# A change to a kernel

A Trainium2 kernel in Tile for eight cores. Each change is traced through the code before it is run; then its result is given, and at the end why.

## The inputs

From the reference program:

~~~python
D_MODEL = 1024
BATCH = 1
SEQ = 256
DEPTH = 2
ATT_HEADS = 8
ATT_KV_HEADS = 2
HEAD_DIM = 64
WINDOW = 128
ATT_BLOCK = 128
ATT_WIDTH = ATT_HEADS * HEAD_DIM
KV_WIDTH = ATT_KV_HEADS * HEAD_DIM
CONV_WIDTH = 512
CONV_K = 3
POOL_SIZES = (2, 4, 8, 16)
POOL_GROUP = 128
POOL_WIDTH = 512
SGU_GROUPS = 4
SGU_CHUNK = 128
SGU_WIDTH = 512
SGU_GROUP = SGU_WIDTH // SGU_GROUPS
N_BRANCH = 4
BRANCH_WIDTH = 512
IN_COLS = ATT_WIDTH + 2 * KV_WIDTH + 3 * CONV_WIDTH + POOL_WIDTH + 2 * SGU_WIDTH + N_BRANCH * D_MODEL
FFN_HIDDEN = 2816
N_EXPERTS = 8
TOP_K = 2
N_DENSE = (DEPTH + 1) // 2
N_MOE = DEPTH // 2
RMS_EPS = 1e-6
NEG_INF = -1e30
kernel_name = "hybrid_gated_multimixer_moe_trunk"
_drawn_inputs = setup_float32
def setup_float32(seed: int = 0) -> dict:
    key = jax.random.key(0)
    ks = jax.random.split(key, 24)
    nrm = lambda k, shape, scale: jax.random.normal(k, shape, jnp.float32) * scale
    gain = lambda k, shape: 1.0 + 0.05 * jax.random.normal(k, shape, jnp.float32)
    return {
        "x": nrm(ks[0], (BATCH, SEQ, D_MODEL), 1.0),
        "ln_mix_g": gain(ks[1], (DEPTH, D_MODEL)),
        "w_in": nrm(ks[2], (DEPTH, D_MODEL, IN_COLS), D_MODEL ** -0.5),
        "attn_sinks": nrm(ks[3], (DEPTH, ATT_HEADS), 1.0),
        "conv_w": nrm(ks[4], (DEPTH, CONV_K, CONV_WIDTH), CONV_K ** -0.5),
        "pool_w": nrm(ks[5], (DEPTH, len(POOL_SIZES), POOL_GROUP, POOL_GROUP), POOL_GROUP ** -0.5),
        "pool_scale": gain(ks[6], (DEPTH, POOL_WIDTH)),
        "sgu_w": nrm(ks[7], (DEPTH, SGU_GROUPS, SGU_CHUNK, SGU_CHUNK), SGU_CHUNK ** -0.5),
        "sgu_b": gain(ks[8], (DEPTH, SGU_GROUPS, SGU_CHUNK)),
        "w_branch": nrm(ks[9], (DEPTH, N_BRANCH, BRANCH_WIDTH, D_MODEL), BRANCH_WIDTH ** -0.5),
        "w_out": nrm(ks[10], (DEPTH, D_MODEL, D_MODEL), D_MODEL ** -0.5),
        "ln_ffn_g": gain(ks[11], (DEPTH, D_MODEL)),
        "dense_w_gate": nrm(ks[12], (N_DENSE, D_MODEL, FFN_HIDDEN), D_MODEL ** -0.5),
        "dense_w_up": nrm(ks[13], (N_DENSE, D_MODEL, FFN_HIDDEN), D_MODEL ** -0.5),
        "dense_w_down": nrm(ks[14], (N_DENSE, FFN_HIDDEN, D_MODEL), FFN_HIDDEN ** -0.5),
        "router_w": nrm(ks[15], (N_MOE, D_MODEL, N_EXPERTS), D_MODEL ** -0.5),
        "router_b": nrm(ks[16], (N_MOE, N_EXPERTS), 0.01),
        "moe_w_gate": nrm(ks[17], (N_MOE, N_EXPERTS, D_MODEL, FFN_HIDDEN), D_MODEL ** -0.5),
        "moe_w_up": nrm(ks[18], (N_MOE, N_EXPERTS, D_MODEL, FFN_HIDDEN), D_MODEL ** -0.5),
        "moe_w_down": nrm(ks[19], (N_MOE, N_EXPERTS, FFN_HIDDEN, D_MODEL), FFN_HIDDEN ** -0.5),
        "ln_final_g": gain(ks[20], (D_MODEL,)),
    }
def setup_float32(seed=0):
    import zlib
    import numpy as np
    out = dict(_drawn_inputs(seed))
    spreads = {}
    factors = {'attn_sinks': 2.871, 'router_b': 6.418}
    for name, (base, spread) in spreads.items():
        noise = np.random.default_rng([zlib.crc32(name.encode()), seed]).standard_normal(out[name].shape)
        drawn = base * np.exp(spread * noise) if base else spread * noise
        out[name] = __import__('jax').numpy.asarray(drawn.astype(out[name].dtype))
    for name, factor in factors.items():
        out[name] = (out[name] * factor).astype(out[name].dtype)
    return out
def setup_inputs():
    return {k: jnp.asarray(v).astype(jnp.bfloat16) for k, v in setup_float32(0).items()}
~~~

## The kernel

This version passes the check below. Parts that the changes do not touch are left out, as marked.

~~~python
import ml_dtypes
import numpy as np
import concourse.bass as bass
from concourse import mybir
F32 = mybir.dt.float32
BF = mybir.dt.bfloat16
ALU = mybir.AluOpType
ACTF = mybir.ActivationFunctionType
AX = mybir.AxisListType
D = 1024
S = 256
IN_COLS = 7936
COL_Q, COL_K, COL_V, COL_C, COL_P, COL_U, COL_SV, COL_G = 0, 512, 640, 768, 2304, 2816, 3328, 3840
# ... lines 14 to 20 stand in the diff
def input_shard_spec():
    return {
        "attn_sinks": (None, ALL),
        "conv_w": (None, None, ALL),
        "pool_w": (None, PAIR, None, "hbm"),
# ... lines 26 to 32 stand in the diff
        "dense_w_up": (None, None, ALL),
        "dense_w_down": (None, ALL, None),
        "moe_w_gate": (None, ALL, None, None),
        "moe_w_up": (None, ALL, None, None),
        "moe_w_down": (None, ALL, None, None),
    }
def _tables():
    p = np.arange(128)[:, None]
    f = np.arange(128)[None, :]
    ident = (p == f).astype(np.float32)
    neg = -1e30
    m_prev = np.where(f > p, 0.0, neg)
    m_cur = np.where(f <= p, 0.0, neg)
# ... lines 46 to 53 stand in the diff
    for w in (2, 4, 8, 16):
        cnt = np.minimum(t + 1, w)
# ... lines 56 to 62 stand in the diff
def kernel(tc, ins, outs):
    nc = tc.nc
    out = outs[0]
    pe, dve, act, pool_e, sp = nc.tensor, nc.vector, nc.scalar, nc.gpsimd, nc.sync
    pid = sp.partition_id()
    tab_np, bands_np, f32_np, sel_np = _tables()
    tab_d = nc.inline_tensor(tab_np, name="tab_c")
    bands_d = nc.inline_tensor(bands_np, name="bands_c")
    f32_d = nc.inline_tensor(f32_np, name="f32_c")
    sel_d = nc.inline_tensor(sel_np, name="sel_c")
# ... lines 73 to 75 left out
    with es:
        cst = es.enter_context(tc.sbuf_pool(name="cst", bufs=1))
        exch = es.enter_context(tc.sbuf_pool(name="exch", bufs=1))
        wts = es.enter_context(tc.sbuf_pool(name="wts", bufs=1))
        wk = es.enter_context(tc.sbuf_pool(name="wk", bufs=1))
        wk2 = es.enter_context(tc.sbuf_pool(name="wk2", bufs=2))
        ps = es.enter_context(tc.psum_pool(name="ps", bufs=1))
        cnt = [0]
        def T(pool, shape, dt=BF, name=None, tag=None, **kw):
            cnt[0] += 1
            nm = f"{name}_{cnt[0]}"
            return pool.tile(shape, dt, name=nm, tag=tag or nm, **kw)
        def mm(dt=F32, shape=None):
# ... lines 89 to 102 stand in the diff
        cc = es.enter_context(tc.collective(replica_groups=[list(range(8))],
                                            shared_outs=[r_br[:], r_mg[:], r_x[:], r_st[:], r_a2a[:]], sems=NSEM))
        nsem = [0]
        es.enter_context(tc.manual_schedule(engines={ET.PE, ET.DVE, ET.Activation, ET.Pool, ET.SP}))
        def send(dst, src, kind):
            sem = cc.sems[nsem[0]]
            nsem[0] += 1
            n = cc.remote_dma_broadcast_einops(dst, src, remote_sem=sem, **kind)
            return sem, n, dst
        def land(tok):
            cc.wait_inc(tok[0], tok[1], acquire=[tok[2]])
        SYNC = mybir.DependencyInfo(mybir.DependencyClass.Sync, mybir.DependencyReason.DATA)
        def load(out_, in_, gate=None):
            i = sp.dma_start(out=out_, in_=in_)
            if gate is not None:
                tc.add_manual_dep(i.ins, gate.ins.name, SYNC, reason="load order")
        def mul(out_, a, b):
            return dve.tensor_tensor(out=out_, in0=a, in1=b, op=ALU.mult)
        XT = 45056 + 19 * 4096
# ... lines 122 to 137 stand in the diff
            pass
        def mix_tiles():
# ... lines 140 to 147 stand in the diff
            src = ins["w_in"][l].rearrange("(k p) c -> p k c", p=128)
            def cols(dst, off, n):
                load(dst, src[:, :, bass.ds(off, n)], gate)
            cols(w.w1[:, :, 0:64], pid * 64 + COL_Q, 64)
            cols(w.w1[:, :, 128:192], (pid // 4) * 64 + COL_K, 64)
            cols(w.w1[:, :, 64:128], pid * 64 + COL_C, 64)
            cols(w.w1[:, :, 192:256], pid * 64 + (COL_C + 512), 64)
            cols(w.w2[:, :, 0:64], (pid // 4) * 64 + COL_V, 64)
            cols(w.w2[:, :, 64:192], (pid // 2) * 128 + COL_P, 128)
# ... lines 157 to 207 stand in the diff
        pool_e.memset(mhalf[:], -0.5)
        zpad = T(cst, [128, 258], name="zpad")
        pool_e.memset(zpad[:], 0.0)
        scrap = T(ps, [128, 512], F32, name="scrap", tag="scrap")
        def warm(n, after=None):
            for _ in range(n):
# ... lines 214 to 219 stand in the diff
            junk = T(wts, [128, D], name="junk", offset=XT + b * 2048)
            act.activation(junk[:], xin[:, b], ACTF.Square, accum_out=ssq[:, b:b + 1])
        for k in range(0, 8, 2):
            tp = mm(BF, [128, 1024])
            for kk in range(2):
                for b in range(2):
                    pe.transpose(tp[:, kk * 256 + b * 128:kk * 256 + b * 128 + 128],
                                 xin[:, b, (k + kk) * 128:(k + kk + 1) * 128], ident)
            for kk in range(2):
                if kk:
                    act.activation(x0g[:, k + kk], tp[:, kk * 256:kk * 256 + 256], ACTF.Copy,
                                   scale=gmixf[:, k + kk:k + kk + 1])
                else:
                    dve.tensor_scalar(out=x0g[:, k + kk], in0=tp[:, kk * 256:kk * 256 + 256],
                                      scalar1=gmixf[:, k + kk:k + kk + 1], scalar2=None, op0=ALU.mult)
        def make_rstd(ssq_ap, out_=None):
            r = out_ if out_ is not None else T(wk2, [128, 2], F32, name="rstd", tag="rstd")
# ... lines 237 to 248 left out
        def ssq_landed():
            s_ = T(wk2, [128, 2], F32, name="ssx", tag="ssx")
            dve.tensor_reduce(out=s_[:], in_=r_st[:].rearrange("p r b -> p b r"), axis=AX.X, op=ALU.add)
            return s_
        xres = T(cst, [128, 256], F32, name="xres")
        xresg = T(cst, [128, 256], F32, name="xresg")
        gowf = T(cst, [128, 4], F32, name="gowf")
        hgow = T(cst, [128, 4], F32, name="hgow")
        snkn = T(cst, [128, 2], F32, name="snkn")
        snkf = T(cst, [128, 2], F32, name="snkf")
        plsf = T(cst, [64, 2], F32, name="plsf")
        rbf = T(cst, [128, 8], F32, name="rbf")
        cvf = T(cst, [128, 2, 3], F32, name="cvf")
        diag = []
        wsT = []
        def layer_consts():
            dve.tensor_copy(snkf[:], snk[:])
# ... lines 266 to 302 stand in the diff
                for k in range(8):
                    pe.matmul(p[:, 0:256], lhsT=w.w1[:, k, i * 128:i * 128 + 128], rhs=xg[:, k, :],
                              start=(k == 0), stop=(k == 7))
                return p
            def vproj(b):
                p = mm()
                for k in range(8):
                    pe.matmul(p[:, 0:256], lhsT=xg[:, k, b * 128:b * 128 + 128], rhs=w.w2[:, k, :],
                              start=(k == 0), stop=(k == 7))
                return p
            if tok is None:
                rstd = make_rstd(ssq[:])
                rbc = make_rbc(rstd)
# ... lines 316 to 318 left out
            else:
                land(tok[0])
                land(tok[1])
                rstd = make_rstd(ssq_landed()[:])
                p1 = proj(0)
                p2 = proj(1)
                rbc = make_rbc(rstd)
            t1 = T(wk, [128, 256], name="t1", tag="t31")
# ... lines 327 to 333 stand in the diff
            sc = sm()
            pe.matmul(sc[:, 0:384], lhsT=ident, rhs=amask, start=True, stop=False)
            pe.matmul(sc[:, 0:128], lhsT=t1[0:64, 0:128], rhs=t2[0:64, 0:128], start=False, stop=False)
            pe.matmul(sc[:, 128:384], lhsT=t1[0:64, 128:256], rhs=t2[0:64, 0:256], start=False, stop=True)
            act.activation(vps[:, 0], pv0[:, 0:256], ACTF.Copy, scale=rstd[:, 0:1])
            mx = T(wk2, [128, 2], F32, name="mx", tag="mx")
            dve.reduce_max(out=mx[:, 0:1], in_=sc[:, 0:128], axis=AX.X)
            dve.reduce_max(out=mx[:, 1:2], in_=sc[:, 128:384], axis=AX.X)
            nm = T(wk2, [128, 2], F32, name="nm", tag="nm")
            dve.tensor_scalar(out=nm[:], in0=mx[:], scalar1=-0.125, scalar2=snkn[:, l:l + 1], op0=ALU.mult, op1=ALU.min)
            pr = T(wk, [128, 384], name="pr", tag="pr")
            sums = T(wk2, [128, 2], F32, name="sums", tag="sums")
            se = T(wk2, [128, 2], F32, name="se", tag="se")
            act.activation(pr[:, 0:128], sc[:, 0:128], ACTF.Exp, bias=nm[:, 0:1], scale=0.125, accum_out=sums[:, 0:1])
            act.activation(pr[:, 128:384], sc[:, 128:384], ACTF.Exp, bias=nm[:, 1:2], scale=0.125,
                           accum_out=sums[:, 1:2])
            act.activation(se[:], nm[:], ACTF.Exp, bias=snkf[:, l:l + 1], scale=1.0)
# ... lines 351 to 357 left out
            dve.tensor_scalar(out=prn[:, 128:384], in0=pr[:, 128:384], scalar1=sums[:, 1:2], scalar2=None,
                              op0=ALU.mult)
            act.activation(vps[:, 1], pv1[:, 0:256], ACTF.Copy, scale=rstd[:, 1:2])
            pool_e.tensor_tensor(out=zpad[64:128, 2:258], in0=t2[64:128], in1=t3[64:128], op=ALU.mult)
            pp = mm()
            pe.matmul(pp[:, 0:128], lhsT=vps[:, 0, 64:192], rhs=bands[:, 0:128], start=True, stop=True)
            pe.matmul(pp[:, 128:256], lhsT=vps[:, 0, 64:192], rhs=bands[:, 128:256], start=True, stop=False)
            tpp = sm(BF, [128, 1024])
            for i in range(3):
                pe.transpose(tpp[:, i * 128:i * 128 + 128], prn[:, i * 128:i * 128 + 128], ident)
            pT = T(wk, [128, 384], name="pT", tag="pT")
            act.copy(pT[:], tpp[:, 0:384])
            pe.matmul(pp[:, 128:256], lhsT=vps[:, 1, 64:192], rhs=bands[:, 256:384], start=False, stop=True)
            pl = T(wk, [128, 256], name="pl", tag="pl")
            dve.tensor_copy(pl[:], pp[:, 0:256])
            sg = mm()
# ... lines 374 to 380 stand in the diff
                pe.matmul(cp[64:128, 0:256], lhsT=diag[l][64:128, j], rhs=zpad[64:128, j:j + 256],
                          start=(j == 0), stop=(j == 2))
            o = sm()
            pe.matmul(o[0:64, 0:128], lhsT=vps[:, 0, 0:64], rhs=pT[:, 0:128], start=True, stop=True)
            pe.matmul(o[0:64, 128:256], lhsT=vps[:, 0, 0:64], rhs=pT[:, 128:256], start=True, stop=False)
# ... lines 386 to 436 stand in the diff
            return xs, tx, ts, gate
        wfg = T(wts, [128, 8, FH], name="wfg", offset=W_FFN)
        wfu = T(wts, [128, 8, FH], name="wfu", offset=W_FFN + 5632)
        wfd = T(wts, [128, 3, D], name="wfd", offset=W_FFN + 11264)
        def load_ffn_gu(gate):
            load(wfg[:], ins["dense_w_gate"][0].rearrange("(k p) c -> p k c", p=128), gate)
            load(wfu[:], ins["dense_w_up"][0].rearrange("(k p) c -> p k c", p=128), gate)
        def load_ffn_d(gate):
            load(wfd[:, 0:2], ins["dense_w_down"][0, 0:256].rearrange("(k p) c -> p k c", p=128), gate)
            load(wfd[0:96, 2], ins["dense_w_down"][0, 256:352], gate)
        ORDER = [6, 7, 8, 9, 10, 0, 1, 2, 3, 4, 5]
        wgu, wdn = {}, {}
        def load_gu(c, gate=None):
            pair = []
            for q, nm_ in enumerate(("moe_w_gate", "moe_w_up")):
                t = T(wts, [128, 8, 256], name="wgu", offset=WGU + (c * 2 + q) * 4096)
                load(t[:], ins[nm_][0, 0].rearrange("(k p) c -> p k c", p=128)[:, :, c * 256:c * 256 + 256], gate)
                pair.append(t)
            wgu[c] = pair
        def load_dn(c, gate=None):
            t = T(wts, [128, 2, D], name="wdn", offset=c * 4096)
            load(t[:], ins["moe_w_down"][0, 0, c * 256:c * 256 + 256].rearrange("(k p) c -> p k c", p=128), gate)
# ... lines 459 to 532 stand in the diff
            pe.transpose(tpx[:, b * 128:b * 128 + 128], xres[:, b * 128:b * 128 + 128], identf)
        dve.tensor_copy(xrt[:].rearrange("p b d -> p (b d)"), tpx[:, 0:256])
        land(tx)
        lgp = sm()
        for b in range(2):
            for k in range(8):
                pe.matmul(lgp[:, b * 8:b * 8 + 8], lhsT=r_x[:, k, b * 128:b * 128 + 128], rhs=rw[:, k],
                          start=(k == 0), stop=(k == 7))
# ... lines 541 to 550 stand in the diff
        ixf = T(wk, [128, 2, 2], F32, name="ixf")
        msk = T(wk, [128, 2, 8], name="msk")
        oh = T(wk, [128, 2, 8], F32, name="oh")
        cmb = T(wk, [128, 2, 8], F32, name="cmb")
        for b in range(2):
            dve.scalar_tensor_tensor(out=lg[:, b], in0=lgp[:, b * 8:b * 8 + 8], scalar=rstd[:, b:b + 1], in1=rbf[:],
                                     op0=ALU.mult, op1=ALU.add)
# ... lines 558 to 560 left out
            dve.max_index(out=ix[:, b], in_max=m8[:, b], in_values=lg[:, b])
        dve.tensor_copy(ixf[:], ix[:, :, 0:2])
        for b in range(2):
            dve.tensor_scalar(out=oh[:, b], in0=iota[:, 0:8], scalar1=ixf[:, b, 0:1], scalar2=None, op0=ALU.is_equal)
        for b in range(2):
            dve.scalar_tensor_tensor(out=msk[:, b], in0=iota[:, 0:8], scalar=ixf[:, b, 1:2], in1=oh[:, b],
                                     op0=ALU.is_equal, op1=ALU.add)
# ... lines 568 to 578 stand in the diff
            dve.scalar_tensor_tensor(out=posw[:, b], in0=pos[:, b * 8:b * 8 + 8], scalar=1.0, in1=sel[:], op0=ALU.mult,
                                     op1=ALU.mult, accum_out=po[:, b:b + 1])
        def gather_rows(c0, n):
            it = iotm[:, c0:c0 + n]
            pb = T(wk, [128, 2, n], name="pb", tag="pb")
            for b in range(2):
                dve.tensor_scalar(out=pb[:, b], in0=it, scalar1=po[:, b:b + 1], scalar2=None, op0=ALU.is_equal)
            hg = T(wk, [128, 8, n], name="hg", tag="hg")
            for k0 in (0, 4):
                q = mm()
                for k in range(4):
                    for b in range(2):
                        pe.matmul(q[:, k * n:k * n + n], lhsT=hn[:, b, k0 + k], rhs=pb[:, b], start=(b == 0),
                                  stop=(b == 1))
                if k0:
                    act.copy(hg[:, 4:8].rearrange("p k n -> p (k n)"), q[:, 0:4 * n])
# ... lines 595 to 598 left out
        def weights_of_combine():
# ... lines 600 to 607 left out
            act.activation(ew[:], dm[:], ACTF.Exp)
            w1t = T(wk, [128, 2], F32, name="w1t")
            dve.tensor_scalar(out=w1t[:], in0=ew[:], scalar1=2.0, scalar2=2.0, op0=ALU.mult, op1=ALU.add)
            dve.reciprocal(out=w1t[:], in_=w1t[:])
            mul(ew[:], ew[:], w1t[:])
            for b in range(2):
                dve.tensor_scalar(out=oh[:, b], in0=iota[:, 0:8], scalar1=ixf[:, b, 0:1], scalar2=w1t[:, b:b + 1],
                                  op0=ALU.is_equal, op1=ALU.mult)
                dve.tensor_scalar(out=cmb[:, b], in0=iota[:, 0:8], scalar1=ixf[:, b, 1:2], scalar2=ew[:, b:b + 1],
                                  op0=ALU.is_equal, op1=ALU.mult)
            dve.tensor_tensor(out=cmb[:], in0=cmb[:], in1=oh[:], op=ALU.add)
            return cmaxi
        def moe_pass(c0, n, ry, first):
            it = iotm[:, c0:c0 + n]
            hg = gather_rows(c0, n)
# ... lines 623 to 633 stand in the diff
                return pw
            def scatter_t(b, pw):
                tq = sm(BF, [128, 1024])
                for e in range(8):
                    pe.transpose(tq[0:n, e * 128:e * 128 + 128], pw[:, e, 0:n], ident)
                act.copy(pwT[0:n, b].rearrange("p e t -> p (e t)"), tq[0:n, :])
            pend = None
            nd = 0
            def down(hts, aa):
                nonlocal nd
                for i, (c, h) in enumerate(hts):
                    for y, o0 in ((y0, 0), (y1, 512)):
# ... lines 646 to 648 left out
            for gi, grp in enumerate(groups):
                hts = [(c, h) for c in grp for h in range(2)]
                pg, pu = mm(), mm()
# ... lines 652 to 673 left out
            ys = T(wk, [128, 8, 128], name="ys", tag="ys")
# ... lines 675 to 703 left out
        ts = send(r_st[:], fst[:], AG)
        tx = send(r_f, fs[:].rearrange("p b d -> p (b d)"), AG)
# ... lines 706 to 713 left out
~~~

## The check

Each version is built for the chip and then run in the instruction-level simulator with its race detector on. The run must end, and the outputs must be finite and agree with the reference within bounds. A version can fail by a data race, a semaphore race, a deadlock, NaN or inf, wrong values, a read of memory that it has not written, or a refusal by the build. The simulator fills memory that was never written with NaN and refuses most reads of bytes that still belong to an earlier tile. Tile gives a tile its slot at its first write; tiles of one tag take their slots in the order in which the code first writes them, while other ready work may be reordered; a deadlock over slots is found when the kernel is built.

## Change 1, to the kernel above

~~~diff
--- before.py
+++ after.py
@@ -14,7 +14,7 @@
 FH = 352
 EH = 2816
 NHT = 22
-CAP = 64
+CAP = 96
 EPS = 1e-6
 ALL = ("core_a", "core_b", "hbm")
 PAIR = ("core_a", "core_b")
@@ -26,7 +26,7 @@
         "pool_scale": (None, ALL),
         "sgu_w": (None, PAIR, None, None),
         "sgu_b": (None, PAIR, None),
-        "w_branch": (None, None, None, ALL),
+        "w_branch": (None, "hbm", None, PAIR),
         "w_out": (None, None, ALL),
         "ln_ffn_g": (None, ALL),
         "dense_w_gate": (None, None, ALL),
@@ -46,8 +46,7 @@
     amask = np.concatenate([m_cur, m_prev, m_cur], axis=1)
     upper = (p <= f).astype(np.float32)
     strict = (p < f).astype(np.float32)
-    ones = np.ones((128, 128), np.float32)
-    tab = np.concatenate([ident, amask, upper, strict, ones], axis=1)
+    tab = np.concatenate([ident, amask, upper, strict], axis=1)
     bands = []
     t = np.arange(256)[None, :]
     s = np.arange(256)[:, None]
@@ -56,7 +55,7 @@
         m = ((s <= t) & (s > t - w)) / cnt - (s == t)
         bands.append(np.concatenate([m[:128, :128], m[:128, 128:], m[128:, 128:]], axis=1))
     bands = np.concatenate(bands, axis=1)
-    f32 = np.concatenate([ident, ones, np.broadcast_to(np.arange(256)[None, :], (128, 256))], axis=1)
+    f32 = np.broadcast_to(np.arange(256)[None, :], (128, 256))
     sel = np.concatenate([np.broadcast_to(np.eye(8)[e][None, :], (128, 8)) for e in range(8)], axis=1)
     return (tab.astype(ml_dtypes.bfloat16), bands.astype(ml_dtypes.bfloat16),
             np.ascontiguousarray(f32, dtype=np.float32), np.ascontiguousarray(sel, dtype=np.float32))
@@ -89,14 +88,13 @@
             return T(ps, shape or [128, 512], dt, name="mm", tag="mm", bufs=4)
         def sm(dt=F32, shape=None):
             return T(ps, shape or [128, 512], dt, name="sm", tag="sm", bufs=2)
-        r_br = T(exch, [128, 8, 512], name="r_br")
-        r_mg = T(exch, [128, 8, 256], name="r_mg")
+        r_br = T(exch, [128, 8, 256], name="r_br")
+        r_mg = T(exch, [128, 2, 8, 256], name="r_mg")
         r_x = T(exch, [128, 8, 256], name="r_x")
         r_st = T(exch, [128, 8, 2], F32, name="r_st")
         r_a2a = T(exch, [128, 8, 256], name="r_a2a")
-        r_xt = r_a2a
-        r_y = r_mg[:].rearrange("p r f -> p (r f)")[:, 0:1024].rearrange("p (r f) -> p r f", r=8)
-        r_f = r_br[:].rearrange("p r f -> p (r f)")[:, 0:2048].rearrange("p (r f) -> p r f", r=8)
+        r_y = r_mg[:].rearrange("p i r f -> p (i r f)")[:, 0:1024].rearrange("p (r f) -> p r f", r=8)
+        r_f = r_br[:]
         AG = dict(repeat="R p f -> S p R f")
         A2A = dict(rearrange="R p S f -> S p R f")
         NSEM = 18
@@ -122,16 +120,17 @@
         xin = T(wts, [128, 2, D], name="xin", offset=XT + 4096)
         for b in range(2):
             load(xin[:, b], ins["x"][0, b * 128:b * 128 + 128])
-        tab = T(cst, [128, 896], name="tab")
-        ident, amask, upper, strict, ones = (tab[:, 0:128], tab[:, 128:512], tab[:, 512:640],
-                                             tab[:, 640:768], tab[:, 768:896])
+        tab = T(cst, [128, 768], name="tab")
+        ident, amask, upper, strict = tab[:, 0:128], tab[:, 128:512], tab[:, 512:640], tab[:, 640:768]
         act.dma_start(out=tab[:], in_=tab_d[:, :])
         gmix = T(cst, [128, 8], name="gmix")
         act.dma_start(out=gmix[:], in_=ins["ln_mix_g"][0].rearrange("(k p) -> p k", p=128),
                       allow_slow_non_contiguous=True)
-        tf = T(cst, [128, 512], F32, name="tf")
-        act.dma_start(out=tf[:], in_=f32_d[:, :])
-        identf, onesf, iota = tf[:, 0:128], tf[:, 128:256], tf[:, 256:512]
+        ones = T(cst, [128, 128], name="ones")
+        dve.memset(ones[:], 1.0)
+        onesf = T(cst, [128, 128], F32, name="onesf")
+        dve.memset(onesf[:], 1.0)
+        identf = T(cst, [128, 128], F32, name="identf")
         W_FFN = 24 * 1024 + 512
         WGU = 22 * 2048
         class MixW:
@@ -140,8 +139,8 @@
             w = MixW()
             w.w1 = T(wts, [128, 8, 384], name="w1", offset=0)
             w.w2 = T(wts, [128, 8, 256], name="w2", offset=6144)
-            w.w3 = T(wts, [128, 8, 4, 128], name="w3", offset=10240)
-            w.wb = T(wts, [128, 2, 8, 128], name="wb", offset=18432)
+            w.w3 = T(wts, [128, 8, 2, 256], name="w3", offset=10240)
+            w.wb = T(wts, [128, 8, 256], name="wb", offset=18432)
             w.wo = T(wts, [128, 8, 128], name="wo", offset=22528)
             return w
         def load_proj(w, l, gate=None):
@@ -157,51 +156,57 @@
             cols(w.w2[:, :, 192:256], pid * 64 + COL_SV, 64)
             cols(w.w1[:, :, 320:384], pid * 64 + (COL_C + 1024), 64)
             cols(w.w1[:, :, 256:320], pid * 64 + COL_U, 64)
-        def load_gates(w, l, gate=None):
+        def load_gates(w, l, j, gate=None):
             src = ins["w_in"][l].rearrange("(k p) c -> p k c", p=128)
-            for n in range(4):
-                load(w.w3[:, :, n, :], src[:, :, bass.ds(pid * 128 + (COL_G + n * 1024), 128)], gate)
+            load(w.w3[:, :, j, :],
+                 src[:, :, bass.ds((pid % 2) * 2048 + (pid // 2) * 256 + (COL_G + j * 1024), 256)], gate)
         def load_branch(w, l, gate=None):
-            for n in range(4):
-                load(w.wb[64 * (n % 2):64 * (n % 2) + 64, n // 2],
-                     ins["w_branch"][l, n].rearrange("(r p) c -> p r c", p=64), gate)
+            for j in range(2):
+                load(w.wb[64 * j:64 * j + 64], ins["w_branch"][l, j].rearrange("(r p) c -> p r c", p=64), gate)
         def load_out(w, l, gate=None):
             load(w.wo[:], ins["w_out"][l].rearrange("(k p) c -> p k c", p=128), gate)
         mw0 = mix_tiles()
         load_proj(mw0, 0)
-        load_gates(mw0, 0)
+        load_gates(mw0, 0, 0)
+        load_gates(mw0, 0, 1)
         load_branch(mw0, 0)
         load_out(mw0, 0)
-        apid = act.partition_id()
+        ppid = pool_e.partition_id()
+        snk = T(cst, [128, 2], name="snk")
+        pool_e.dma_start(out=snk[:], in_=ins["attn_sinks"].rearrange("l h -> h l").broadcast_to([128, 2]),
+                         allow_slow_non_contiguous=True)
+        convw = T(cst, [128, 2, 3], name="convw")
+        pool_e.dma_start(out=convw[64:128], in_=ins["conv_w"].rearrange("l j c -> c l j"),
+                         allow_slow_non_contiguous=True)
+        sgw = T(cst, [128, 2, 128], name="sgw")
+        pool_e.dma_start(out=sgw[:], in_=ins["sgu_w"].rearrange("l g t s -> t (l g) s"))
+        sgb = T(cst, [1, 2, 128], name="sgb")
+        pool_e.dma_start(out=sgb[:], in_=ins["sgu_b"].rearrange("l g t -> g l t"))
+        bands = T(cst, [128, 384], name="bands")
+        pool_e.dma_start(out=bands[:], in_=bands_d[:, bass.ds((ppid // 2) * 384, 384)])
+        plw = T(cst, [128, 2, 64], name="plw")
+        pool_e.dma_start(out=plw[:], in_=ins["pool_w"].rearrange("l g c d -> c (l g) d"))
+        pls = T(cst, [64, 2], name="pls")
+        pool_e.dma_start(out=pls[:], in_=ins["pool_scale"].rearrange("l c -> c l"), allow_slow_non_contiguous=True)
         xown = T(cst, [128, 2, 128], name="xown")
-        act.dma_start(out=xown[:], in_=ins["x"][0].rearrange("(b p) d -> p b d", p=128)[:, :, bass.ds(apid * 128, 128)])
-        bands = T(cst, [128, 384], name="bands")
-        act.dma_start(out=bands[:], in_=bands_d[:, bass.ds((apid // 2) * 384, 384)])
-        convw = T(cst, [128, 2, 3], name="convw")
-        act.dma_start(out=convw[64:128], in_=ins["conv_w"].rearrange("l j c -> c l j"), allow_slow_non_contiguous=True)
-        snk = T(cst, [128, 2], name="snk")
-        act.dma_start(out=snk[:], in_=ins["attn_sinks"].rearrange("l h -> h l").broadcast_to([128, 2]),
-                      allow_slow_non_contiguous=True)
-        sgw = T(cst, [128, 2, 128], name="sgw")
-        act.dma_start(out=sgw[:], in_=ins["sgu_w"].rearrange("l g t s -> t (l g) s"))
-        sgb = T(cst, [1, 2, 128], name="sgb")
-        act.dma_start(out=sgb[:], in_=ins["sgu_b"].rearrange("l g t -> g l t"))
-        plw = T(cst, [128, 2, 64], name="plw")
-        act.dma_start(out=plw[:], in_=ins["pool_w"].rearrange("l g c d -> c (l g) d"))
-        pls = T(cst, [64, 2], name="pls")
-        act.dma_start(out=pls[:], in_=ins["pool_scale"].rearrange("l c -> c l"), allow_slow_non_contiguous=True)
         gow = T(cst, [128, 4], name="gow")
-        act.dma_start(out=gow[:, 0:2], in_=ins["ln_ffn_g"].rearrange("l p -> p l"), allow_slow_non_contiguous=True)
-        act.dma_start(out=gow[:, 2:3], in_=ins["ln_mix_g"][1:2].rearrange("l p -> p l")[bass.ds(apid * 128, 128)],
-                      allow_slow_non_contiguous=True)
         sel = T(cst, [128, 8], F32, name="sel")
-        act.dma_start(out=sel[:], in_=sel_d[:, bass.ds(apid * 8, 8)])
         rw = T(cst, [128, 8, 8], name="rw")
-        act.dma_start(out=rw[:], in_=ins["router_w"][0].rearrange("(k p) e -> p k e", p=128))
         rb = T(cst, [128, 8], name="rb")
-        act.dma_start(out=rb[:], in_=ins["router_b"].broadcast_to([128, 8]))
         gfin = T(cst, [128, 128], name="gfin")
-        act.dma_start(out=gfin[:], in_=ins["ln_final_g"][None, :][:, bass.ds(apid * 128, 128)].broadcast_to([128, 128]))
+        iota = T(cst, [128, 256], F32, name="iota")
+        def late_params(gate):
+            load(xown[:], ins["x"][0].rearrange("(b p) d -> p b d", p=128)[:, :, bass.ds(pid * 128, 128)], gate)
+            sp.dma_start(out=gow[:, 0:2], in_=ins["ln_ffn_g"].rearrange("l p -> p l"), allow_slow_non_contiguous=True)
+            sp.dma_start(out=gow[:, 2:3], in_=ins["ln_mix_g"][1:2].rearrange("l p -> p l")[bass.ds(pid * 128, 128)],
+                         allow_slow_non_contiguous=True)
+        def router_params(gate):
+            load(sel[:], sel_d[:, bass.ds(pid * 8, 8)], gate)
+            load(rw[:], ins["router_w"][0].rearrange("(k p) e -> p k e", p=128), gate)
+            load(rb[:], ins["router_b"].broadcast_to([128, 8]), gate)
+            load(gfin[:], ins["ln_final_g"][None, :][:, bass.ds(pid * 128, 128)].broadcast_to([128, 128]), gate)
+            load(iota[:], f32_d[:, :], gate)
+        late_params(None)
         negid = T(cst, [128, 128], name="negid")
         iotm = T(cst, [128, 256], F32, name="iotm")
         mhalf = T(cst, [128, 2], F32, name="mhalf")
@@ -214,6 +219,7 @@
                 pe.matmul(scrap[:], lhsT=ident, rhs=tab[:, 128:640], start=True, stop=True)
         gmixf = T(cst, [128, 8], F32, name="gmixf")
         dve.tensor_copy(gmixf[:], gmix[:])
+        dve.tensor_copy(identf[:], ident)
         ssq = T(cst, [128, 2], F32, name="ssq")
         x0g = T(wts, [128, 8, 256], name="x0g", offset=XT + 8192)
         for b in range(2):
@@ -266,37 +272,39 @@
             dve.tensor_scalar(out=snkn[:], in0=snk[:], scalar1=-1.0, scalar2=None, op0=ALU.mult)
             dve.tensor_copy(cvf[64:128], convw[64:128])
             dve.tensor_copy(plsf[:], pls[:])
-            dve.tensor_copy(gowf[:, 0:3], gow[:, 0:3])
-            dve.tensor_scalar(out=hgow[:, 0:3], in0=gow[:, 0:3], scalar1=0.5, scalar2=None, op0=ALU.mult)
-            dve.tensor_copy(rbf[:], rb[:])
+            tp_ = sm(BF, [128, 1024])
+            for l in range(2):
+                pe.transpose(tp_[:, l * 128:128 + l * 128], sgw[:, l], ident)
+            for l in range(2):
+                w = T(cst, [128, 128], name="wsT")
+                mul(w[:], tp_[:, l * 128:128 + l * 128], upper)
+                wsT.append(w)
+                dg = T(cst, [128, 3, 64], name="cdiag")
+                for j in range(3):
+                    pool_e.tensor_scalar(out=dg[64:128, j], in0=tab[64:128, 64:128], scalar1=cvf[64:128, l, j:j + 1],
+                                         scalar2=None, op0=ALU.mult)
+                diag.append(dg)
+        def residual_consts():
             tp_ = sm(BF, [128, 1024])
             for b in range(2):
                 pe.transpose(tp_[:, b * 128:b * 128 + 128], xown[:, b], ident)
-            for l in range(2):
-                pe.transpose(tp_[:, 256 + l * 128:384 + l * 128], sgw[:, l], ident)
+            dve.tensor_copy(gowf[:, 0:3], gow[:, 0:3])
+            dve.tensor_scalar(out=hgow[:, 0:3], in0=gow[:, 0:3], scalar1=0.5, scalar2=None, op0=ALU.mult)
             dve.tensor_copy(xres[:], tp_[:, 0:256])
             dve.tensor_scalar(out=xresg[:], in0=xres[:], scalar1=gowf[:, 0:1], scalar2=None, op0=ALU.mult)
-            for l in range(2):
-                w = T(cst, [128, 128], name="wsT")
-                mul(w[:], tp_[:, 256 + l * 128:384 + l * 128], upper)
-                wsT.append(w)
-                dg = T(cst, [128, 3, 64], name="cdiag")
-                for j in range(3):
-                    dve.tensor_scalar(out=dg[64:128, j], in0=tab[64:128, 64:128], scalar1=cvf[64:128, l, j:j + 1],
-                                      scalar2=None, op0=ALU.mult)
-                diag.append(dg)
         def router_consts():
+            dve.tensor_copy(rbf[:], rb[:])
             dve.tensor_scalar(out=negid[:], in0=ident, scalar1=-1024.0, scalar2=None, op0=ALU.mult)
-            dve.tensor_scalar(out=iotm[:], in0=iota, scalar1=-1024.0, scalar2=None, op0=ALU.add)
+            dve.tensor_scalar(out=iotm[:], in0=iota[:], scalar1=-1024.0, scalar2=None, op0=ALU.add)
         def send_stats(sqsrc):
             sq = T(wk, [128, 256], name="sq", tag="sq")
             act.activation(sq[:], sqsrc, ACTF.Square)
             p = sm()
             for b in range(2):
-                pe.matmul(p[:, b:b + 1], lhsT=sq[:, b * 128:b * 128 + 128], rhs=tab[:, 768:769], start=True, stop=True)
+                pe.matmul(p[:, b:b + 1], lhsT=sq[:, b * 128:b * 128 + 128], rhs=ones[:, 0:1], start=True, stop=True)
             st = T(wk, [128, 2], F32, name="st", tag="st")
-            dve.tensor_copy(st[:], p[:, 0:2])
-            return send(r_st[:], st[:], AG)
+            gate = dve.tensor_copy(st[:], p[:, 0:2])
+            return send(r_st[:], st[:], AG), gate
         def mixer(l, xg, tok, w, first_consts, loads):
             def proj(i):
                 p = mm()
@@ -327,7 +335,20 @@
             t2 = T(wk, [128, 256], name="t2", tag="t32")
             t3 = T(wk, [128, 256], name="t3", tag="t33")
             vps = T(wk, [128, 2, 256], name="vps", tag="vps")
-            ybr = T(wk, [128, 2, 256], name="ybr", tag="ybr")
+            ybr = T(wk, [128, 4, 2, 256], name="ybr", tag="ybr")
+            th = T(wk, [128, 2, 2, 256], name="th", tag="ys")
+            gall = T(wk, [128, 2, 2, 256], F32, name="gall", tag="hn")
+            mall = T(wk, [128, 2, 2, 256], F32, name="mall", tag="pwT")
+            def gates(j):
+                p = mm()
+                for i in range(2):
+                    for k in range(8):
+                        pe.matmul(p[:, i * 256:i * 256 + 256], lhsT=w.w3[:, k, j, i * 128:i * 128 + 128],
+                                  rhs=xg[:, k, :], start=(k == 0), stop=(k == 7))
+                g = gall[:, j]
+                for i in range(2):
+                    mul(g[:, i], p[:, i * 256:i * 256 + 256], rbc[:])
+                act.activation(th[:, j], g, ACTF.Tanh, scale=0.5)
             mul(t1[:], p1[:, 0:256], rbc[:])
             mul(t2[:], p2[:, 0:256], rbc[:])
             pv0 = vproj(0)
@@ -374,7 +395,7 @@
             for b in range(2):
                 pe.matmul(sg[0:64, b * 128:b * 128 + 128], lhsT=vps[:, b, 192:256], rhs=wsT[l][:], start=True,
                           stop=False)
-                pe.matmul(sg[0:64, b * 128:b * 128 + 128], lhsT=tab[0:1, 768:832], rhs=sgb[0:1, l], start=False,
+                pe.matmul(sg[0:64, b * 128:b * 128 + 128], lhsT=ones[0:1, 0:64], rhs=sgb[0:1, l], start=False,
                           stop=True)
             cp = mm()
             for j in range(3):
@@ -386,51 +407,51 @@
             pe.matmul(o[0:64, 128:256], lhsT=vps[:, 1, 0:64], rhs=pT[:, 256:384], start=False, stop=True)
             pq = mm()
             pe.matmul(pq[0:64, 0:256], lhsT=plw[:, l], rhs=pl[:], start=True, stop=True)
-            mul(ybr[64:128, 1], sg[0:64, 0:256], t3[0:64])
-            mul(ybr[64:128, 0], cp[64:128, 0:256], t1[64:128])
-            last = act.copy(ybr[0:64, 0], o[0:64, 0:256])
-            act.activation(ybr[0:64, 1], pq[0:64, 0:256], ACTF.Copy, scale=plsf[:, l:l + 1])
-            tb = send(r_br[:], ybr[:].rearrange("p n t -> p (n t)"), AG)
+            mul(ybr[64:128, 0, 1], sg[0:64, 0:256], t3[0:64])
+            mul(ybr[64:128, 0, 0], cp[64:128, 0:256], t1[64:128])
+            act.activation(ybr[0:64, 0, 1], pq[0:64, 0:256], ACTF.Copy, scale=plsf[:, l:l + 1])
+            last = act.copy(ybr[0:64, 0, 0], o[0:64, 0:256])
+            dve.tensor_copy(ybr[64:128, 1:4].rearrange("p s n t -> p s (n t)"),
+                            ybr[64:128, 0:1].rearrange("p s n t -> p s (n t)").broadcast_to([64, 3, 512]))
+            dve.tensor_copy(ybr[0:64, 1:4].rearrange("p s n t -> p s (n t)"),
+                            ybr[0:64, 0:1].rearrange("p s n t -> p s (n t)").broadcast_to([64, 3, 512]))
+            tm = []
+            tb = send(r_br[:], ybr[:].rearrange("p s n t -> p (s n) t"), A2A)
             loads[0](last)
-            th = T(wk, [128, 4, 256], name="th", tag="th")
-            for n in range(4):
-                p = mm()
-                for k in range(8):
-                    pe.matmul(p[:, 0:256], lhsT=w.w3[:, k, n], rhs=xg[:, k, :], start=(k == 0), stop=(k == 7))
-                g = T(wk2, [128, 256], name="g", tag="g")
-                mul(g[:], p[:, 0:256], rbc[:])
-                act.activation(th[:, n], g[:], ACTF.Tanh, scale=0.5)
+            for j in range(2):
+                gates(j)
+            if tok is None:
+                residual_consts()
             land(tb)
-            ups = [mm() for _ in range(4)]
-            for h in range(2):
+            for i in range(2):
+                ups = mm()
                 for r in range(8):
-                    for n in (2 * h, 2 * h + 1):
-                        lo = 64 * (n % 2)
-                        pe.matmul(ups[n][:, 0:256], lhsT=w.wb[lo:lo + 64, h, r],
-                                  rhs=r_br[lo:lo + 64, r, h * 256:h * 256 + 256],
-                                  start=(r == 0), stop=(r == 7))
-            ms = T(wk, [128, 4, 256], F32, name="ms", tag="pwT")
-            for n in range(4):
-                dve.scalar_tensor_tensor(out=ms[:, n], in0=th[:, n], scalar=1.0, in1=ups[n][:, 0:256], op0=ALU.add,
-                                         op1=ALU.mult)
-                if n in (1, 2):
-                    dve.tensor_tensor(out=ms[:, n], in0=ms[:, n - 1], in1=ms[:, n], op=ALU.add)
-            mg = T(wk, [128, 256], name="mg", tag="mg")
-            last = dve.tensor_tensor(out=mg[:], in0=ms[:, 2], in1=ms[:, 3], op=ALU.add)
-            tm = send(r_mg[:], mg[:], AG)
+                    for j in range(2):
+                        pe.matmul(ups[:, j * 256:j * 256 + 256],
+                                  lhsT=w.wb[64 * j:64 * j + 64, r, i * 128:i * 128 + 128],
+                                  rhs=r_br[64 * j:64 * j + 64, r], start=(r == 0), stop=(r == 7))
+                ms = mall[:, i]
+                dve.scalar_tensor_tensor(out=ms, in0=th[:, :, i], scalar=1.0,
+                                         in1=ups[:].rearrange("p (j t) -> p j t", j=2), op0=ALU.add, op1=ALU.mult)
+                mg = T(wk2, [128, 256], name="mg", tag="mg")
+                last = dve.tensor_tensor(out=mg[:], in0=ms[:, 0], in1=ms[:, 1], op=ALU.add)
+                tm.append(send(r_mg[:, i], mg[:], AG))
+            warm(5)
             loads[1](last)
-            land(tm)
             p = mm()
-            for r in range(8):
-                pe.matmul(p[:, 0:256], lhsT=w.wo[:, r], rhs=r_mg[:, r], start=(r == 0), stop=(r == 7))
+            for i in range(2):
+                land(tm[i])
+                for r in range(8):
+                    pe.matmul(p[:, 0:256], lhsT=w.wo[:, 2 * (r // 2) + i], rhs=r_mg[:, i, r],
+                              start=(i == 0 and r == 0), stop=(i == 1 and r == 7))
             return p
         def new_x(src, gcol, nextg):
             xs = T(wk, [128, 256], name="xs", tag="xs")
-            gate = dve.scalar_tensor_tensor(out=xs[:], in0=src, scalar=hgow[:, gcol:gcol + 1], in1=xresg[:],
+            dve.scalar_tensor_tensor(out=xs[:], in0=src, scalar=hgow[:, gcol:gcol + 1], in1=xresg[:],
                                             op0=ALU.mult, op1=ALU.add)
             tx = send(r_x[:], xs[:], AG)
             dve.scalar_tensor_tensor(out=xres[:], in0=src, scalar=0.5, in1=xres[:], op0=ALU.mult, op1=ALU.add)
-            ts = send_stats(xres[:])
+            ts, gate = send_stats(xres[:])
             if nextg is not None:
                 dve.tensor_scalar(out=xresg[:], in0=xres[:], scalar1=gowf[:, nextg:nextg + 1], scalar2=None,
                                   op0=ALU.mult)
@@ -459,74 +480,78 @@
             wdn[c] = t
         p = mixer(0, x0g, None, mw0, True, (load_ffn_gu, load_ffn_d))
         xs, tx, ts, gate = new_x(p[:, 0:256], 0, 2)
-        router_consts()
         mw1 = mix_tiles()
         load_proj(mw1, 1, gate)
-        load_gates(mw1, 1, gate)
+        router_params(gate)
         land(tx)
         land(ts)
         rstd = make_rstd(ssq_landed()[:])
         act_t = []
         rbc = None
+        dacc = [T(ps, [128, 512], F32, name="dacc", tag=t, **kw) for t, kw in
+                (("y0", {}), ("scrap", {}))] + [None, None]
+        def ffn_down(h):
+            n = 128 if h < 2 else 96
+            for j in range(8):
+                pe.matmul(dacc[j // 2][:, (j % 2) * 256:(j % 2) * 256 + 256],
+                          lhsT=wfd[0:n, h, j * 128:j * 128 + 128], rhs=act_t[h][0:n], start=(h == 0), stop=(h == 2))
         for h in range(3):
             n = 128 if h < 2 else 96
-            pg, pu = mm(), mm()
-            for k in range(8):
-                pe.matmul(pg[0:n, 0:256], lhsT=wfg[:, k, h * 128:h * 128 + n], rhs=r_x[:, k], start=(k == 0),
-                          stop=(k == 7))
-            for k in range(8):
-                pe.matmul(pu[0:n, 0:256], lhsT=wfu[:, k, h * 128:h * 128 + n], rhs=r_x[:, k], start=(k == 0),
-                          stop=(k == 7))
+            pgu = mm()
+            pg, pu = pgu[0:n, 0:256], pgu[0:n, 256:512]
+            for dst, wf in ((pg, wfg), (pu, wfu)):
+                for k in range(8):
+                    pe.matmul(dst, lhsT=wf[:, k, h * 128:h * 128 + n], rhs=r_x[:, k], start=(k == 0), stop=(k == 7))
             if rbc is None:
                 rbc = make_rbc(rstd)
             gs = T(wk2, [128, 256], F32, name="gs", tag="gs")
-            mul(gs[0:n], pg[0:n, 0:256], rbc[0:n])
+            mul(gs[0:n], pg, rbc[0:n])
             tt = T(wk2, [128, 256], F32, name="tt", tag="mt")
             act.activation(tt[0:n], gs[0:n], ACTF.Tanh, scale=0.5)
+            us = T(wk2, [128, 256], F32, name="us", tag="g")
+            mul(us[0:n], pu, rbc[0:n])
             dve.scalar_tensor_tensor(out=tt[0:n], in0=tt[0:n], scalar=1.0, in1=gs[0:n], op0=ALU.add, op1=ALU.mult)
             a = T(wk, [128, 256], name="a", tag=f"act{h}")
-            mul(a[0:n], tt[0:n], pu[0:n, 0:256])
+            mul(a[0:n], tt[0:n], us[0:n])
             act_t.append(a)
+        dacc[2:4] = [sm(), sm()]
+        for h in range(3):
+            ffn_down(h)
         snd = T(wts, [128, 8, 256], name="snd", offset=XT + 4096)
-        for j in range(8):
-            p = mm()
-            for h in range(3):
-                n = 128 if h < 2 else 96
-                pe.matmul(p[:, 0:256], lhsT=wfd[0:n, h, j * 128:j * 128 + 128], rhs=act_t[h][0:n], start=(h == 0),
-                          stop=(h == 2))
+        for j in range(4):
+            d_ = snd[:, 2 * j:2 * j + 2].rearrange("p j t -> p (j t)")
             if j % 2:
-                gate = act.copy(snd[:, j], p[:, 0:256])
+                gate = act.copy(d_, dacc[j][:])
             else:
-                dve.tensor_copy(snd[:, j], p[:, 0:256])
+                dve.tensor_copy(d_, dacc[j][:])
         ta = send(r_a2a[:], snd[:], A2A)
-        load_branch(mw1, 1, gate)
+        warm(5)
+        load_gates(mw1, 1, 0, gate)
         land(ta)
         p = mm()
         for r in range(8):
             pe.matmul(p[:, 0:256], lhsT=ident, rhs=r_a2a[:, r], start=(r == 0), stop=(r == 7))
-        yt = T(wk2, [128, 256], F32, name="yt", tag="gs")
-        mul(yt[:], p[:, 0:256], rbc[:])
-        xs, tx, ts, gate = new_x(yt[:], 2, 1)
+        warm(5)
+        xs, tx, ts, gate = new_x(p[:, 0:256], 2, 1)
+        load_gates(mw1, 1, 1, gate)
+        load_branch(mw1, 1, gate)
         load_out(mw1, 1, gate)
         load_gu(ORDER[0], gate)
         load_gu(ORDER[1], gate)
+        router_consts()
         def after_br(g):
+            load_gu(ORDER[2], g)
             load_dn(ORDER[0], g)
+        def after_mg(g):
             load_dn(ORDER[1], g)
-        def after_mg(g):
-            load_gu(ORDER[2], g)
         p = mixer(1, r_x, (tx, ts), mw1, False, (after_br, after_mg))
         xs, tx, ts, gate = new_x(p[:, 0:256], 1, None)
         for i in range(3, 11):
             load_gu(ORDER[i], gate)
-            load_dn(ORDER[i - 1], gate)
+            if i < 10:
+                load_dn(ORDER[i - 1], gate)
+        load_dn(ORDER[9], gate)
         load_dn(ORDER[10], gate)
-        tp_ = sm(BF, [128, 1024])
-        for b in range(2):
-            pe.transpose(tp_[:, b * 128:b * 128 + 128], xs[:, b * 128:b * 128 + 128], ident)
-        xt = T(wk, [128, 256], name="xt", tag="xt")
-        dve.tensor_copy(xt[:], tp_[:, 0:256])
-        tt_ = send(r_xt[:], xt[:], AG)
         xrt = T(wk, [128, 2, 128], F32, name="xrt")
         tpx = sm()
         for b in range(2):
@@ -541,10 +566,12 @@
         land(ts)
         rstd = T(wk, [128, 2], F32, name="rstdm")
         make_rstd(ssq_landed()[:], rstd)
-        land(tt_)
         hn = T(wk, [128, 2, 8, 128], name="hn")
         for b in range(2):
-            act.activation(hn[:, b], r_xt[:, :, b * 128:b * 128 + 128], ACTF.Copy, scale=rstd[:, b:b + 1])
+            tp_ = mm(BF, [128, 1024])
+            for k in range(8):
+                pe.transpose(tp_[:, k * 128:k * 128 + 128], r_x[:, k, b * 128:b * 128 + 128], ident)
+            act.activation(hn[:, b].rearrange("p k d -> p (k d)"), tp_[:], ACTF.Copy, scale=rstd[:, b:b + 1])
         lg = T(wk, [128, 2, 8], F32, name="lg")
         m8 = T(wk, [128, 2, 8], F32, name="m8")
         ix = T(wk, [128, 2, 8], mybir.dt.uint32, name="ix")
@@ -568,11 +595,11 @@
         pos = sm()
         pe.matmul(pos[:, 0:8], lhsT=negid[:], rhs=msk[:, 0], start=True, stop=False)
         pe.matmul(pos[:, 0:8], lhsT=strict, rhs=msk[:, 0], start=False, stop=True)
-        pe.matmul(pos[:, 8:16], lhsT=ones, rhs=msk[:, 0], start=True, stop=False)
+        pe.matmul(pos[:, 8:16], lhsT=ones[:], rhs=msk[:, 0], start=True, stop=False)
         pe.matmul(pos[:, 8:16], lhsT=negid[:], rhs=msk[:, 1], start=False, stop=False)
         pe.matmul(pos[:, 8:16], lhsT=strict, rhs=msk[:, 1], start=False, stop=True)
-        pe.matmul(pos[:, 16:24], lhsT=ones, rhs=msk[:, 0], start=True, stop=False)
-        pe.matmul(pos[:, 16:24], lhsT=ones, rhs=msk[:, 1], start=False, stop=True)
+        pe.matmul(pos[:, 16:24], lhsT=ones[:], rhs=msk[:, 0], start=True, stop=False)
+        pe.matmul(pos[:, 16:24], lhsT=ones[:], rhs=msk[:, 1], start=False, stop=True)
         posw = T(wk, [128, 2, 8], F32, name="posw")
         po = T(wk, [128, 2], F32, name="po")
         for b in range(2):
@@ -623,11 +650,12 @@
             y0 = T(ps, [128, 512], F32, name="y0", tag="y0")
             y1 = scrap if first else T(ps, [128, 512], F32, name="y1", tag="scrap")
             pwT = T(wk, [128, 2, 8, 128], name="pwT", tag="pwT")
+            pws = T(wk, [128, 2, 8, CAP], name="pws", tag="ybr")
             groups = [ORDER[i:i + 2] for i in range(0, 11, 2)]
             side = []
             cnt_ = None
             def scatter_weights(b):
-                pw = T(wk2, [128, 8, CAP], name="pw", tag="pw")
+                pw = pws[:, b]
                 for e in range(8):
                     dve.tensor_scalar(out=pw[:, e, 0:n], in0=it, scalar1=posm[:, b, e:e + 1],
                                       scalar2=cmb[:, b, e:e + 1], op0=ALU.is_equal, op1=ALU.mult)
~~~

### Trace

1. Hunks in order.
- CAP goes from 64 to 96; `w_branch` is sharded on "hbm" and PAIR.
- The tables lose `ones` and the f32 identity; `tab` is 768 wide.
- `r_br` is [128,8,256], `r_mg` [128,2,8,256]; `r_xt` goes.
- `ones`, `onesf`, `identf` are built on chip; `iota` becomes a loaded tile.
- `w3` and `wb` change shape; gates are loaded per j.
- Parameter loads move to Pool, `late_params` and `router_params`.
- Constants split into `layer_consts`, `residual_consts`, `router_consts`; `send_stats` returns a pair.
- The mixer gets `ybr` of four copies, `th`/`gall`/`mall` on tags ys/hn/pwT, an A2A branch exchange, two `tm` sends, and `warm(5)`.
- The dense FFN gets `dacc` on tags y0, scrap and two sm slots, plus more `warm(5)`.
- The transposed send is replaced by PE transposes of `r_x`; `pws` takes tag ybr.

2. Table names. Is any reader of the removed `tab` columns left? `tab[:, 768:769]` becomes `ones[:, 0:1]`, `tab[0:1, 768:832]` becomes `ones[0:1, 0:64]`, and the `pos` matmuls use `ones[:]`. `warm` reads `tab[:, 128:640]`, inside 768. `identf` is copied from `ident` before `tpx`. `iota` is loaded in `router_params` ahead of `router_consts`, which is traced before its readers. The names hold.

3. Branch exchange. `ybr` as "p (s n) t" gives destination S = 2s+n, so core S receives half n = S%2, copied for s = 0..3. Core 0 gets attention (rows 0-63) and conv (64-127); core 1 gets pool and sgu. Gate columns are `(pid % 2) * 2048 + (pid // 2) * 256 + j*1024`: core 1 takes branches 2 and 3, core 7 the last 256 columns of each. `wb[64*j:...]` matches rows 64*j of `r_br`. For `r_mg[:, i, r]`, sender r owns columns (r//2)*256 + i*128, which is block 2*(r//2)+i, as `w.wo[:, 2 * (r // 2) + i]` says; r=0, 3 and 7 give blocks i, 2+i and 6+i. The two cores of a pair supply partial sums, which the wo matmul adds. Mapping is sound.

4. Semaphores. Sends up to the MoE: mixer 3, new_x 2, `ta` 1, new_x 2, mixer 3, new_x 2, total 13; before it was 2+2+1+2+2+2+1 = 12. The two final sends make 15. The MoE sends stand in lines left out, so their number against NSEM = 18 is not settled by print.

5. Space. `ybr` grows by 3072 bytes; `gall` at tag "hn" is 4096 new bytes, because `hn` itself has no tag and takes its numbered name; `th`, `xt` and `pw` give back 4608. Net growth is a few KiB, and the total cannot be formed from the printed lines.

6. PSUM slots. The pool holds mm 4, sm 2, scrap 1 and y0 1: eight banks, all in use. Does `dacc` fit? `dacc[0]` takes y0, which has no printed earlier user. `dacc[1]` is `T(ps, [128, 512], F32, name="dacc", tag="scrap")`, with `kw` empty, so bufs is the pool's 1. The only slot of that tag belongs to the tile `scrap = T(ps, [128, 512], F32, name="scrap", tag="scrap")`.

7. Who writes `scrap` first? `warm` issues `pe.matmul(scrap[:], ...)`. The mixer now has `warm(5)` after the `tm` sends, so mixer 0 writes `scrap` before the FFN. At that write the tile takes the slot. Is it finished with before `dacc[1]`?

8. Later accesses of the same tile object: `warm(5)` after `ta`, `warm(5)` before the second `new_x`, `warm(5)` in mixer 1, and `y1 = scrap if first else T(...)` in the first MoE pass. None rebinds `scrap`. A tile's release depends on all its accessors, so the slot is freed only after the first MoE pass.

9. Now `ffn_down(0)`, j=2: `pe.matmul(dacc[1][:, 0:256], ..., start=True)` is the first write of `dacc[1]` and must wait for that release. The first `warm(5)` after `ta` comes later in the PE order, and its place is fixed further by data: `ta` sends `snd`, which is copied from `dacc[1]` (j=1 of the evacuation), and r_a2a feeds `new_x`, mixer 1 and the MoE pass whose `y1` is `scrap`. So `dacc[1]` waits for the release, the release for the MoE's writes to `scrap`, and those for `dacc[1]`. Reordering ready work cannot break a cycle that goes through data. It closes on itself: a slot deadlock, found when the kernel is built.

10. Were the cycle absent, would the `dacc` sums be right? In `ffn_down`, h is outer and j inner, `start=(h == 0)`, two j per bank. At h=0, j=0 starts on columns 0-255, then j=1 starts on 256-511 of the same bank. On the Trainium skill's PSUM page a first matmul clears the written bits of the whole 2 KiB bank in the quadrants it writes. At h=1, j=0 therefore finds its bits clear and overwrites, so the h=0 part is lost for j = 0, 2, 4, 6. That is a wrong value.

11. The same form appears in `ups`: r outer, j inner, `start=(r == 0)`, both halves in one bank. At r=1, j=0 overwrites its r=0 product. Here j also selects partitions 0-63 or 64-127 of the operands, so two row tiles write one bank; the page on PSUM says such writes must be kept apart. The earlier code had a separate `ups[n]` per branch. Both are faults of execution, met only if the build succeeds.

12. Remaining places. In `gates`, i is outer and k inner, so each half finishes before the next start; later data of the first half stays readable. The `pg`/`pu` pair is likewise sequential. The wo group has one start, at i=0, r=0. `us` multiplies `pu` by `rbc` before `wfd`, replacing `yt`; a per-token scale commutes with the down projection. `scalar_tensor_tensor` on `ups` has one PSUM input, `th` being in SBUF. Pool's `cdiag` ops read only SBUF. `q` in `gather_rows` at n=96 fills 384 of 512 columns.

13. Weighing. Three faults stand: the slot cycle on tag "scrap", the interleaved starts in `dacc`, and those in `ups` with its row tiles. The cycle comes from tile lifetimes and the data path of step 9, holds on every schedule, and is met at build time, before any value is computed. The forecast is a deadlock over the scrap slot; should the builder somehow free `scrap` early, the faults of steps 10 and 11 would remain.

Verdict before the run: it deadlocks (chance of passing: 4 in 100).

### Result

The version deadlocked.

~~~text
concourse.bass_interp.DeadlockException: Deadlock detected!
Tile dacc_115_539 (needed by I-631, InstMatmult from kernel.py::496) is waiting for a slot of tag 'scrap' of pool 'ps' (bufs=1); all of that tag's slots are held by scrap_35_187.
If the tiles on a line above must be live at the same time, raise bufs= for their tag or give some of them another tag.
Core 0, ins I-632, InstMatmult from kernel.py::496 deadlocked waiting for instruction I-631, InstMatmult from kernel.py::496 to start in instruction I-632
Core 0, ins I-633, InstMatmult from kernel.py::496 deadlocked waiting for instruction I-632, InstMatmult from kernel.py::496 to start in instruction I-633
Core 0, ins I-639, InstMatmult from kernel.py::496 deadlocked waiting for instruction I-632, InstMatmult from kernels/tile_own_b
~~~

## Trying a fix

Steps 6 to 9 found it: `dacc_115_539`, the `dacc[1]` needed by matmul I-631 at line 496, waits for tag 'scrap' (bufs=1), held by `scrap_35_187`. The repair reuses tile `scrap` there, and also mends the interleaved groups of steps 10 and 11.

~~~diff
--- before.py
+++ after.py
@@ -425,13 +425,14 @@
             land(tb)
             for i in range(2):
-                ups = mm()
+                ups = [mm(), mm()]
                 for r in range(8):
                     for j in range(2):
-                        pe.matmul(ups[:, j * 256:j * 256 + 256],
+                        pe.matmul(ups[j][:, 0:256],
                                   lhsT=w.wb[64 * j:64 * j + 64, r, i * 128:i * 128 + 128],
                                   rhs=r_br[64 * j:64 * j + 64, r], start=(r == 0), stop=(r == 7))
                 ms = mall[:, i]
-                dve.scalar_tensor_tensor(out=ms, in0=th[:, :, i], scalar=1.0,
-                                         in1=ups[:].rearrange("p (j t) -> p j t", j=2), op0=ALU.add, op1=ALU.mult)
+                for j in range(2):
+                    dve.scalar_tensor_tensor(out=ms[:, j], in0=th[:, j, i], scalar=1.0, in1=ups[j][:, 0:256],
+                                             op0=ALU.add, op1=ALU.mult)
                 mg = T(wk2, [128, 256], name="mg", tag="mg")
                 last = dve.tensor_tensor(out=mg[:], in0=ms[:, 0], in1=ms[:, 1], op=ALU.add)
@@ -489,9 +490,8 @@
         act_t = []
         rbc = None
-        dacc = [T(ps, [128, 512], F32, name="dacc", tag=t, **kw) for t, kw in
-                (("y0", {}), ("scrap", {}))] + [None, None]
-        def ffn_down(h):
-            n = 128 if h < 2 else 96
-            for j in range(8):
+        dacc = [T(ps, [128, 512], F32, name="dacc", tag="y0"), scrap, None, None]
+        def ffn_down(j):
+            for h in range(3):
+                n = 128 if h < 2 else 96
                 pe.matmul(dacc[j // 2][:, (j % 2) * 256:(j % 2) * 256 + 256],
                           lhsT=wfd[0:n, h, j * 128:j * 128 + 128], rhs=act_t[h][0:n], start=(h == 0), stop=(h == 2))
@@ -516,6 +516,6 @@
             act_t.append(a)
         dacc[2:4] = [sm(), sm()]
-        for h in range(3):
-            ffn_down(h)
+        for j in range(8):
+            ffn_down(j)
         snd = T(wts, [128, 8, 256], name="snd", offset=XT + 4096)
         for j in range(4):
~~~

Writing `dacc[1]` into `scrap` asks for no second slot, and the later `warm` calls wait only for its copy into `snd`. Each dense group now finishes before the next start in its bank, and each row tile of the branch product has its own bank, with four mm slots for four `ups` tiles. Risks left are the space total and the MoE lines left out, at the new CAP. Success is likely. Chance of passing: 77 in 100.

The patched version passed the check.

The passing run confirms the reuse of `scrap`; the patch cures the fault. It was not run on a chip. The regrouped `ffn_down` and the split `ups` went in with it, so no run shows that either was needed. The patch gives up the single bank of `ups` and its one joined `scalar_tensor_tensor` per `i`. The printed code shows no other place to mend.

## Why change 1 failed

The rule is on the `ps` line and in the message: the pool has `bufs=1`, so tag `scrap` has one slot, and the tile that was written first keeps it until its last accessor. Before the change, the printed lines asked for no other tile of that tag before `y1`, which in the first MoE pass is `scrap` itself.

Of the later uses of `scrap`, the `warm` matmuls read only `ident` and `tab`, so data do not hold them behind `dacc[1]`. The `y1` use is held by data, through `snd` and what `ta` delivers, and that use closes the cycle.

On a chip. The build stops while the instructions are being ordered, so no program exists and nothing reaches a chip.

The trace in hindsight. Steps 6 to 9 decided it. One clause of step 9 is false: data do not fix the place of the `warm(5)` after `ta`; the cycle stands through the `y1` use. The runs settle the slot question only. The faults of steps 10 and 11 were not run alone: in the printed code the second `start` in a bank clears the first half's bits, so even j of `dacc` loses its h=0 part and j=0 of `ups` loses r=0. The patched version has neither: `ffn_down(j)` ends one group before the next starts, and `ups = [mm(), mm()]` also separates the two row tiles. Step 8 rests on the unprinted call of `moe_pass`. The semaphore count of step 4 and the space total of step 5 stayed open on left-out lines; the patched version shows no fault in either.

To carry over. When a change creates a new tile on a tag whose slots are all held, list every later use of the tiles that hold them, helper calls such as `warm` included, and check whether at least one of those tiles has all its uses free to finish without waiting, by data or by engine order, for the new tile's first write.
